# Pacing and prefetch of the convolution tails for token tiles 2 and 3, and the output projection's operand stream split into a start part and a main part

A Trainium2 kernel in Tile, reviewed for correctness before it was run.

## The reference

~~~python
import math
import jax, jax.numpy as jnp
from jax import lax
import numpy as np
D_MODEL = 1024
BATCH = 1
SEQ = 2048
DEPTH = 1
D_MIX = D_MODEL
HEAD_DIM = 64
N_Q_HEADS = 8
N_KV_HEADS = 2
Q_PER_KV = N_Q_HEADS // N_KV_HEADS
D_ATTN = N_Q_HEADS * HEAD_DIM
D_CONV = D_MIX - D_ATTN
CONV_WIDTH = 31
WINDOW = 128
BLOCK = 128
N_BUCKETS = 32
MAX_EXACT = N_BUCKETS // 2
MAX_DISTANCE = 128
D_FF = int(math.ceil(8 * D_MODEL / 3 / 256) * 256)
EPS = 1e-6
D_Q = N_Q_HEADS * HEAD_DIM
D_KV = N_KV_HEADS * HEAD_DIM
D_IN = D_Q + 2 * D_KV + 2 * D_CONV
kernel_name = "hymba_conformer_swa_sink_hybrid"
def rms_norm(x, g):
    xf = x.astype(jnp.float32)
    y = xf * lax.rsqrt(jnp.mean(xf * xf, axis=-1, keepdims=True) + EPS)
    return (y * g.astype(jnp.float32)).astype(x.dtype)
def layer_norm(x, g, b):
    xf = x.astype(jnp.float32)
    mu = jnp.mean(xf, axis=-1, keepdims=True)
    var = jnp.mean(jnp.square(xf - mu), axis=-1, keepdims=True)
    y = (xf - mu) * lax.rsqrt(var + EPS)
    return (y * g.astype(jnp.float32) + b.astype(jnp.float32)).astype(x.dtype)
def t5_causal_bucket(dist):
    is_small = dist < MAX_EXACT
    d = jnp.maximum(dist, 1).astype(jnp.float32)
    large = MAX_EXACT + (jnp.log(d / MAX_EXACT) / math.log(MAX_DISTANCE / MAX_EXACT)
                         * (N_BUCKETS - MAX_EXACT)).astype(jnp.int32)
    large = jnp.minimum(large, N_BUCKETS - 1)
    return jnp.where(is_small, dist, large)
def conformer_conv(u, conv_dw, conv_dw_b, conv_ln_g, conv_ln_b, w_conv_pw):
    a, gate = jnp.split(u, 2, axis=-1)
    h = a * jax.nn.sigmoid(gate)
    h = lax.conv_general_dilated(
        h, conv_dw[:, None, :].astype(h.dtype), window_strides=(1,),
        padding=[(CONV_WIDTH - 1, 0)],
        dimension_numbers=("NWC", "WIO", "NWC"),
        feature_group_count=D_CONV) + conv_dw_b
    h = jax.nn.silu(layer_norm(h, conv_ln_g, conv_ln_b))
    return h @ w_conv_pw
def sliding_window_attention(q, k, v, attn_sinks, rel_bias):
    B, S = q.shape[0], q.shape[1]
    nb = S // BLOCK
    qb = q.reshape(B, nb, BLOCK, N_KV_HEADS, Q_PER_KV, HEAD_DIM)
    pad = ((0, 0), (BLOCK, 0), (0, 0), (0, 0))
    kp, vp = jnp.pad(k, pad), jnp.pad(v, pad)
    def band(t):
        prev = t[:, :S].reshape(B, nb, BLOCK, N_KV_HEADS, HEAD_DIM)
        cur = t[:, BLOCK:].reshape(B, nb, BLOCK, N_KV_HEADS, HEAD_DIM)
        return jnp.concatenate([prev, cur], axis=2)
    kb, vb = band(kp), band(vp)
    scale = 1.0 / math.sqrt(HEAD_DIM)
    s = jnp.einsum("bnqhgd,bnkhd->bnhgqk", qb, kb).astype(jnp.float32) * scale
    qi = jnp.arange(BLOCK)[:, None]
    kj = jnp.arange(2 * BLOCK)[None, :]
    dist = qi + BLOCK - kj
    in_band = (dist >= 0) & (dist < WINDOW)
    bucket = t5_causal_bucket(jnp.maximum(dist, 0))
    bias = rel_bias.astype(jnp.float32)[bucket]
    bias = jnp.transpose(bias, (2, 0, 1)).reshape(N_KV_HEADS, Q_PER_KV, BLOCK, 2 * BLOCK)
    blk = jnp.arange(nb)[:, None, None]
    valid = in_band[None] & ((blk > 0) | (kj[None] >= BLOCK))
    s = jnp.where(valid[None, :, None, None], s + bias, -jnp.inf)
    sink = attn_sinks.astype(jnp.float32).reshape(N_KV_HEADS, Q_PER_KV, 1, 1)
    m = jnp.maximum(jnp.max(s, axis=-1, keepdims=True), sink)
    p = jnp.exp(s - m)
    denom = jnp.sum(p, axis=-1, keepdims=True) + jnp.exp(sink - m)
    p = (p / denom).astype(v.dtype)
    o = jnp.einsum("bnhgqk,bnkhd->bnqhgd", p, vb)
    return o.reshape(B, S, N_Q_HEADS * HEAD_DIM)
def setup_inputs(seed: int = 0) -> dict:
    key = jax.random.key(seed)
    ks = jax.random.split(key, 20)
    f = jnp.float32
    nrm = lambda k, shp, sc: jax.random.normal(k, shp, f) * sc
    gain = lambda k, n: 1.0 + 0.05 * jax.random.normal(k, (n,), f)
    return {
        "x": jax.random.normal(ks[0], (BATCH, SEQ, D_MODEL), f),
        "mix_pre_g": gain(ks[1], D_MODEL),
        "mix_post_g": gain(ks[2], D_MODEL),
        "ffn_pre_g": gain(ks[3], D_MODEL),
        "ffn_post_g": gain(ks[4], D_MODEL),
        "w_in": nrm(ks[5], (D_MODEL, D_IN), D_MODEL ** -0.5),
        "conv_dw": nrm(ks[6], (CONV_WIDTH, D_CONV), CONV_WIDTH ** -0.5),
        "conv_dw_b": nrm(ks[7], (D_CONV,), 0.02),
        "conv_ln_g": gain(ks[8], D_CONV),
        "conv_ln_b": nrm(ks[9], (D_CONV,), 0.02),
        "w_conv_pw": nrm(ks[10], (D_CONV, D_CONV), D_CONV ** -0.5),
        "attn_sinks": nrm(ks[11], (N_Q_HEADS,), 0.5),
        "rel_bias": nrm(ks[12], (N_BUCKETS, N_Q_HEADS), 0.5),
        "w_out": nrm(ks[13], (D_MIX, D_MODEL), D_MIX ** -0.5),
        "w_gate": nrm(ks[14], (D_MODEL, D_FF), D_MODEL ** -0.5),
        "w_up": nrm(ks[15], (D_MODEL, D_FF), D_MODEL ** -0.5),
        "w_down": nrm(ks[16], (D_FF, D_MODEL), D_FF ** -0.5),
    }
def reference(x, mix_pre_g, mix_post_g, ffn_pre_g, ffn_post_g, w_in, conv_dw, conv_dw_b,
              conv_ln_g, conv_ln_b, w_conv_pw, attn_sinks, rel_bias, w_out,
              w_gate, w_up, w_down):
    B, S, _ = x.shape
    h = x
    for _layer in range(DEPTH):
        hn = rms_norm(h, mix_pre_g)
        proj = hn @ w_in
        q = proj[..., :D_Q].reshape(B, S, N_Q_HEADS, HEAD_DIM)
        k = proj[..., D_Q:D_Q + D_KV].reshape(B, S, N_KV_HEADS, HEAD_DIM)
        v = proj[..., D_Q + D_KV:D_Q + 2 * D_KV].reshape(B, S, N_KV_HEADS, HEAD_DIM)
        u = proj[..., D_Q + 2 * D_KV:]
        attn_out = sliding_window_attention(q, k, v, attn_sinks, rel_bias)
        conv_out = conformer_conv(u, conv_dw, conv_dw_b, conv_ln_g, conv_ln_b, w_conv_pw)
        mixed = jnp.concatenate([attn_out, conv_out], axis=-1) @ w_out
        h = h + rms_norm(mixed, mix_post_g)
        hn = rms_norm(h, ffn_pre_g)
        ff = (jax.nn.silu(hn @ w_gate) * (hn @ w_up)) @ w_down
        h = h + rms_norm(ff, ffn_post_g)
    return h
_drawn_inputs = setup_inputs
def setup_inputs(seed=0):
    import zlib
    import numpy as np
    out = dict(_drawn_inputs(seed))
    spreads = {}
    factors = {'conv_ln_b': 3.676, 'attn_sinks': 8.0}
    for name, (base, spread) in spreads.items():
        noise = np.random.default_rng([zlib.crc32(name.encode()), seed]).standard_normal(out[name].shape)
        drawn = base * np.exp(spread * noise) if base else spread * noise
        out[name] = __import__('jax').numpy.asarray(drawn.astype(out[name].dtype))
    for name, factor in factors.items():
        out[name] = (out[name] * factor).astype(out[name].dtype)
    return out
~~~

## The kernel before

This version passed the check below.

Parts that the change does not touch are left out, as marked.

~~~python
import math
from contextlib import ExitStack
import numpy as np
import concourse.bacc as bacc
import concourse.bass as bass
import concourse.tile as tile
from concourse import bass_utils, mybir
from concourse._compat import with_exitstack
from concourse.masks import make_identity
F32 = mybir.dt.float32
F32R = mybir.dt.float32r
BF16 = mybir.dt.bfloat16
I8 = mybir.dt.int8
I32 = mybir.dt.int32
AF = mybir.ActivationFunctionType
ALU = mybir.AluOpType
PSUM = bass.MemoryType.PSUM
DRAM = bass.MemoryType.DRAM
S = 2048
D = 1024
DFF = 2816
P = 128
T = 512
NT = S // T
KC = D // P
NF = DFF // P
TAPS = 31
HALO = TAPS - 1
EPS = 1e-6
NEG = -1e30
@with_exitstack
def layer_kernel(ctx, tc, x, xT, cols, rows, sinks, relb, onehot, w_in, w_four, w_pw, w_out, w_gate, w_up, w_down, out):
    nc = tc.nc
    ctx.enter_context(nc.allow_non_contiguous_dma(reason="broadcast and skewed constant loads"))
    cst = ctx.enter_context(tc.tile_pool(name="cst", bufs=1))
    sb = ctx.enter_context(tc.tile_pool(name="sb", bufs=1))
    ps = ctx.enter_context(tc.tile_pool(name="ps", bufs=1, space=PSUM))
    dr = ctx.enter_context(tc.tile_pool(name="dr", bufs=1, space=DRAM))
# ... lines 39 to 43 left out
    BUFS = dict(x=4, p=4, wx=1, gb=2, hl=8, ql=4, chl=5, mid=4, mb=2, fa=4, at=2, fc=3, glu=2, g2=1, y2=1, yt=1, raw=2, w=6, vd=2)
    def t_(tag, shape, dt=F32):
        return sb.tile(list(shape), dt, tag=tag, name=nm(tag), bufs=BUFS[tag])
    def f4(tag, shape=(P, D)):
        return t_(tag, shape)
    def f2(tag, shape=(P, T)):
# ... lines 50 to 52 left out
    def sm(n, dt=F32):
        kind = "A" if lab[0][0] == "G" else lab[0][0]
        return sb.tile([P, 8], dt, tag="sm" + kind, name=nm("sm"), bufs={"C": 8, "W": 4}.get(kind, 16))[:, 0:n]
    def bank(tag, bufs):
        return ps.tile([P, T], F32, tag=tag, name=nm(tag), bufs=bufs)
# ... lines 58 to 63 left out
    def dve(op):
        def emit(*args, **kw):
# ... lines 66 to 68 left out
            elif pace["main"] is not None and pace["main"] is not pace["tied"]:
                tc.add_manual_dep(
# ... lines 71 to 83 left out
    lead_pe = [None]
    def mat(*args, **kw):
        r = nc.tensor.matmul(*args, **kw)
        if not inlane[0]:
# ... lines 88 to 96 left out
    def run_later():
        for item in later:
            item[0] -= 1
        while later and later[0][0] <= 0:
            later.pop(0)[1]()
    def split_w(raw, tag, low=None, made=False, on_pool=True):
        w = tag if not isinstance(tag, str) else hl(tag)
        if made:
# ... lines 105 to 110 left out
        return w
    def weight(src, low, made, raw=None, on_pool=True):
        if raw is None:
            raw = t_("raw", (P, 2, T))
            nc.sync.dma_start(raw, src)
        return [split_w(raw[:, n], "w", low[n], made, on_pool) for n in range(2)]
    def kweight(u, made, raw=None):
        hs = weight(w_in[u].rearrange("p (a b) -> p a b", a=2), lo_in[u], made, raw, False)
        return [(hs[k // 4][:, 0, (k % 4) * P : (k % 4 + 1) * P], hs[k // 4][:, 1, (k % 4) * P : (k % 4 + 1) * P]) for k in range(KC)]
    def rsqrt(ssq, n, mean_over, beside_taps=True):
        v = sm(n)
        y = sm(n)
# ... lines 123 to 149 left out
    def after_first(first, r, how=mybir.DependencyClass.NoSync):
        tc.add_manual_dep(
# ... lines 152 to 155 left out
        )
    def three(o, pairs, first=True, last=True):
        n = 3 * len(pairs)
        i = 0
# ... lines 160 to 163 left out
    lo_in = dr.tile([2 * KC - 2, 2, P, T], F32, name="lo_in")
    lo_out = dr.tile([2, KC, P, T], F32, name="lo_out")
    ident = cst.tile([P, P], F32, name="ident")
    make_identity(nc, ident)
    NCOL = cols.shape[1]
    colt = cst.tile([P, NCOL], F32, name="colt")
    nc.sync.dma_start(colt, cols)
    junk = cst.tile([P, D], BF16, name="junk")
# ... lines 172 to 182 left out
    ones = cst.tile([P, 1], F32, name="ones")
# ... lines 184 to 192 left out
    lnh = cst.tile([P, 8], F32, name="lnh")
    vts(lnh, colt[:, 20:28], 0.5, None, ALU.mult)
    snk = cst.tile([P, 8], F32, name="snk")
    nc.sync.dma_start(snk, sinks.partition_broadcast(P))
    nsnk = cst.tile([P, 8], F32, name="nsnk")
    vts(nsnk, snk, -1.0, None, ALU.mult)
    mixT = dr.tile([KC, P, S], F32, name="mixT")
    h_scr = dr.tile([S, D], F32, name="h_scr")
    w_join = dr.tile([4, P, D], F32, name="w_join")
    neg = cst.tile([P, 1], F32, name="neg")
    nc.vector.memset(neg, NEG)
    upper = cst.tile([P, P], I8, name="upper")
# ... lines 205 to 208 left out
    kz = cst.tile([P, 2, P + T], F32R, name="kz")
    nc.gpsimd.memset(kz[:, :, 0:P].bitcast(F32), 0.0)
    vtok = cst.tile([P, 5, P], F32, name="vtok")
    glu_scr = dr.tile([4, P, S], F32, name="glu_scr")
    hn_scr = dr.tile([S, D], F32, name="hn_scr")
    y_scr = dr.tile([4, P, S], F32, name="y_scr")
# ... lines 215 to 239 left out
    def sum_squares(t, xs):
# ... lines 241 to 249 left out
        return acc
    def norm_x(t, xs, acc):
        lab[0] = f"A{t}"
        bank_of = mm if t else ct
# ... lines 254 to 287 left out
    def stage_a(t, hn, done_with, hooks, post=None):
        L = f"A{t}"
# ... lines 290 to 411 left out
    def stage_b(t):
        L = f"B{t}"
# ... lines 414 to 474 left out
        def back(b):
# ... lines 476 to 482 left out
            for g in range(2):
                lab[0] = L
                hs = slice(4 * g, 4 * g + 4)
                vtt(pr[:, hs], pr[:, hs], rd[:, hs].unsqueeze(2).to_broadcast([P, 4, P]), ALU.mult)
                pg = f4("p", (P, 2, T))
                o = tr()
                for i in range(4):
                    nc.tensor.transpose(o[:, i * P : (i + 1) * P], pr[:, 4 * g + i], ident)
                freed(act(pg[:, 1], o, AF.Copy))
                if not first:
# ... lines 493 to 500 left out
                    )
                pt.append(pg)
                yield 0.9
            yield YP
            lab[0] = L
            o = tr()
            lead = None
            for kb in (1,) if first else (0, 1):
                for g in (1, 0):
                    sl = slice(64 * g, 64 * g + 64)
                    r = mat(o[sl], vtok[:, b + 1, sl] if kb else vd[:, sl], pt[g][:, kb], start=first or kb == 0, stop=kb == 1)
                    if lead is None:
                        lead = r
# ... lines 514 to 517 left out
            tc.cur_priority = pq
            at = f2("at")
            freed(act(at, o, AF.Copy))
            c0 = t * T + b * P
            nc.scalar.dma_start(
                mixT[0:4, :, c0 : c0 + P].rearrange("c p t -> p c t"), at.rearrange("p (c t) -> p c t", c=4)
            )
            yield 1.8
# ... lines 526 to 536 left out
    def conv_in(t, c):
        n = T if t < 2 else 2 * T
        g = (t_("glu", (P, 544)) if t < 2 else t_("g2", (P, HALO + 2 * T)))[:, 0 : HALO + n]
        if t == 0:
            nc.vector.memset(g[:, 0:HALO], 0.0)
            nc.sync.dma_start(g[:, HALO:], glu_scr[c, :, 0:T])
        else:
            nc.sync.dma_start(g, glu_scr[c, :, t * T - HALO : t * T + n])
        y = f2("fc") if t < 2 and c % 2 else t_("y2", (P, 2 * T))[:, 0:n]
        vts(y, g[:, 0:n], dwh[:, c, 0:1], dwb[:, c : c + 1], ALU.mult, ALU.add)
        return g, y
    def turner(yts, ycs, bank_of):
        def turn(c):
            b = bank_of()
            for s in range(4):
                nc.tensor.transpose(b[:, s * P : (s + 1) * P], ycs[c][:, s * P : (s + 1) * P], ident)
            n = 4 // len(yts)
            for i, yt in enumerate(yts):
                act(yt[:, :, c * P : (c + 1) * P], b[:, i * n * P : (i + 1) * n * P].rearrange("p (s c) -> p s c", c=P), AF.Copy)
        return turn
    def stage_taps(t):
        L = f"C{t}"
        n = T if t < 2 else 2 * T
        for c in range(4):
            while f"g{t if t < 2 else 3}{c}" not in started:
                yield None
            lab[0] = L
            g, y = conv_in(t, c)
            for j in range(1, TAPS):
                stt(y, g[:, j : j + n], dwh[:, c, j : j + 1], y, ALU.mult, ALU.add)
                yield 0.68 if t < 2 else 1.28
                lab[0] = L
            nc.sync.dma_start(y_scr[c, :, t * T : t * T + n], y)
            yield 0.68
    def stage_tail(t, bank_of=ct, sink=None, held=lambda c: False):
        L = f"C{t}"
        lab[0] = L
        if sink:
            yts = [t_("mid", (P, 2, 4 * P)) for _ in range(2)]
        else:
            yts = [t_("yt", (P, 4, 4 * P))]
        ycs = []
        turn = turner(yts, ycs, bank_of)
        for c in range(4):
            lab[0] = L
            y = f2("fc")
            nc.sync.dma_start(y, y_scr[c, :, t * T : (t + 1) * T])
            ycs.append(y)
            turn(c)
            yield 0.5
        lab[0] = L
        rows_ = [yt[:, s] for yt in yts for s in range(yt.shape[1])]
        mv = sm(8).rearrange("p (s a) -> p s a", a=2)
        for s in range(4):
            st = sm(6)
            nc.vector.bn_stats(st, rows_[s])
            nc.vector.bn_aggr(mv[:, s], st)
        r = rsqrt(mv[:, :, 1], 4, 1.0, False)
        nmr = sm(4)
        stt(nmr, mv[:, :, 0], -1.0, r, ALU.mult, ALU.mult)
        yield YL
        lab[0] = L
        for s in range(4):
            act(rows_[s], rows_[s], AF.Identity, scale=r[:, s : s + 1], bias=nmr[:, s : s + 1])
        for c in range(4):
            b = bank_of()
            for s in range(4):
                nc.tensor.transpose(b[:, s * P : (s + 1) * P], rows_[s][:, c * P : (c + 1) * P], ident)
            th = f2("fc")
            act(th, b, AF.Tanh, scale=lnh[:, c : c + 1], bias=lnh[:, 4 + c : 5 + c])
            v = f2("fc")
            act(v, b, AF.Identity, scale=ln_g[:, c : c + 1], bias=ln_b[:, c : c + 1])
            stt(v, th, 1.0, v, ALU.add, ALU.mult)
            nc.sync.dma_start(mixT[4 + c, :, t * T : (t + 1) * T], v)
            started.add(f"v{t}{c}")
            while held(c):
                yield None
            if sink:
                sink(c, v)
            yield 2
            lab[0] = L
    spare = []
    def spare_tile():
        if not spare:
            spare.append(t_("mb", (P, 2, T)))
        return spare[0]
    def stage_join():
        lab[0] = "J0"
        srcs = [w_out[4 + k].rearrange("p (a b) -> p a b", a=2) for k in range(4)]
        srcs += [w_pw[2 * m : 2 * m + 2].rearrange("m p t -> p m t") for m in range(2)]
        raws = {}
        def load(i):
            if i < len(srcs):
                lab[0] = "J0"
                raws[i] = spare_tile() if i % 2 else f4("wx", (P, 2, T))
                nc.sync.dma_start(raws[i], srcs[i])
        load(0)
        load(1)
        yield JL
        right = []
        for k in range(4):
            for n in range(2):
                lab[0] = "J0"
                right.append(split_w(raws[k][:, n], "mid" if k < 2 else "chl", on_pool=False))
            yield JS
            load(k + 2)
            yield JS
        for mp in range(2):
            lab[0] = "J0"
            pair_ = t_("yt", (P, 2, 2, T), F32R)
            left = [split_w(raws[4 + mp][:, m], pair_[:, m], on_pool=False).rearrange("p a (k c) -> p a k c", c=P) for m in range(2)]
            yield 2
            for m in range(2):
                for n in range(2):
                    lab[0] = "J0"
                    o = ct()
                    three(o, [((left[m][:, 0, k], left[m][:, 1, k]), (right[2 * k + n][:, 0], right[2 * k + n][:, 1])) for k in range(4)])
                    z = f2("fa")
# ... lines 655 to 659 left out
    def stage_x():
        lab[0] = "X0"
        rel = cst.tile([32, 8], F32, name="rel")
        nc.sync.dma_start(rel, relb)
        oh = f2("fa", (P, 2 * P))
        nc.sync.dma_start(oh[0:32], onehot)
        pb = tr()
        mat(pb[0:8, 0 : 2 * P], rel, oh[0:32], start=True, stop=True)
        bs = f2("fa", (P, 2 * P))
        nc.vector.tensor_copy(bs[0:8], pb[0:8, 0 : 2 * P])
        b_scr = dr.tile([8, 2 * P], F32, name="b_scr")
# ... lines 671 to 683 left out
        for n in range(2):
            o = tr()
            mat(o, flip, up[:, 4 * n : 4 * n + 4].rearrange("p h k -> p (h k)"), start=True, stop=True)
            nc.vector.tensor_copy(t[:, 4 * n : 4 * n + 4].rearrange("p h k -> p (h k)"), o)
        bias.append(t)
        yield 0.1
    def ss(s):
        return slice((s % 4) * P, (s % 4 + 1) * P)
    def block_half(acc, units, n, first, L, bank_of, s0=0):
        cs = slice(n * T, (n + 1) * T)
        for i in range(len(acc)):
            s = i + s0
            lab[0] = L
            o = bank_of()
            three(o, [((a[s // 4][:, 0, ss(s)], a[s // 4][:, 1, ss(s)]), (w[:, 0], w[:, 1])) for a, w in units])
            if first:
                act(acc[i][:, cs], o, AF.Copy)
            else:
                vtt(acc[i][:, cs], acc[i][:, cs], o, ALU.add)
            yield 0.65 * len(units)
    def load_gb(row):
        gb = []
        for n in range(2):
            t = f2("gb")
            nc.sync.dma_start(t, rows[row, n * T : (n + 1) * T].partition_broadcast(P))
            gb.append(t)
        return gb
    def post_scale(acc, gb, r):
        for n in range(2):
            cs = slice(n * T, (n + 1) * T)
            tied(stt(acc[:, cs], acc[:, cs], r, gb[n], ALU.mult, ALU.mult))
    def stage_w(w, spill, G, atag, htag, mtag, bank_of, norm=None):
        L = f"W{w}"
        lab[0] = L
        acc = [f4(atag) for _ in range(4)]
        def operand(m):
            a = hl(htag)
# ... lines 721 to 723 left out
        def acts(gi, ms=None):
            return [operand(m) for m in ms or load(gi)]
        stage = spare_tile() if w == 1 else None
        def load(gi):
            ms = []
            pair_ = stage if w else t_("wx", (P, 2, T)) if gi == 0 else None
            for c in range(G * gi, G * gi + G):
                ms.append(pair_[:, c % 2] if pair_ is not None else f2(mtag))
                nc.sync.dma_start(ms[-1], mixT[c, :, w * T : (w + 1) * T])
            return ms
        first = load(0)
        if w == 0:
            yield 5.0
            lab[0] = L
        nxt = acts(0, first)
        for gi in range(KC // G):
            aa = nxt
            for n in range(2):
                lab[0] = L
                more = gi + 1 < KC // G
                if n == 0 and more:
                    if G * gi + G == 4:
                        ld.until(f"C{w}")
                        lab[0] = L
                    rows_next = load(gi + 1)
                if n == 1 and more:
                    nxt = acts(gi + 1, rows_next)
                src = w_out[2 * gi : 2 * gi + 2] if gi < 2 else w_join[2 * gi - 4 : 2 * gi - 2]
                ws = weight(src[:, :, n * T : (n + 1) * T].rearrange("c p t -> p c t"),
                            lo_out[n, 2 * gi : 2 * gi + 2], w > 0, on_pool=False)
                yield from block_half(acc, list(zip(aa, ws)), n, gi == 0, L, bank_of)
        last = norm_w(w, spill, acc, mtag)
        if norm:
            norm(last)
        else:
            yield from last
    def row_sums(ws, ma):
        n0, n1 = [slice(w * T, (w + 1) * T) for w in ws]
        def sums(c, a22):
            lab[0] = f"W{ws[0]}"
            a, b = [t_("chl", (P, 2, T)) for _ in range(2)]
            nc.sync.dma_start(a, mixT[c::4, :, n0].rearrange("j p t -> p j t"))
            nc.sync.dma_start(b[:, 0], mixT[c, :, n1])
            (a11, a12), (a21, s3) = [(t[:, 0], t[:, 1]) for t in (a, b)]
            for to, o, p_, op, q_ in ((1, s3, a11, ALU.subtract, a21), (2, a21, a21, ALU.add, a22),
                                      (0, a11, a21, ALU.subtract, a11), (3, a12, a12, ALU.subtract, a11)):
                vtt(o, p_, q_, op)
                nc.sync.dma_start(ma[to, c], o)
        return sums
    def stage_v(ws, ma, mb_, accs, gbs):
        L = f"W{ws[0]}"
        lab[0] = L
        banks = [tr(), tr(), tr(), ct()]
        for acc, tag in zip(accs, ("mid", "chl")):
            acc += [f4(tag) for _ in range(4)]
        n0, n1 = slice(0, T), slice(T, D)
        cols_ = [slice(w * T, (w + 1) * T) for w in ws]
        stage = t_("yt", (P, 2, 2, T))
        steps = [(ty, c) for ty in range(7) for c in range(4)]
        rawa, rawb, opsd = {}, {}, {}
        def left(ty, c):
            if ty < 2:
                return mixT[4 * ty + c : 4 * ty + c + 2, :, cols_[0]]
            if ty == 4:
                return mixT[4 + c : 6 + c, :, cols_[1]]
            return ma[{2: 0, 3: 1, 5: 2, 6: 3}[ty], c : c + 2]
        def right(ty, c):
            if ty in (0, 1, 6):
                return (w_join if ty else w_out)[c : c + 2, :, n1 if ty == 6 else n0]
            return mb_[{2: 1, 3: 2, 4: 3, 5: 0}[ty], c : c + 2]
        def load(h):
            if 2 * h < len(steps):
                lab[0] = L
                rb = t_("raw", (P, 2, T))
                nc.sync.dma_start(rb, right(*steps[2 * h]).rearrange("j p t -> p j t"))
                ra = stage[:, h % 2]
                nc.sync.dma_start(ra, left(*steps[2 * h]).rearrange("j p t -> p j t"))
                for j in range(2):
                    rawa[2 * h + j], rawb[2 * h + j] = ra[:, j], rb[:, j]
        def split(i):
            if i < len(steps):
                lab[0] = L
                b = split_f(rawb[i], hl("w"))
                lo(rawb.pop(i), b, False)
                a = split_f(rawa[i], hl("ql"))
                lo(rawa.pop(i), a, False)
                opsd[i] = a, b
        def after(ty, b):
            lab[0] = L
            o = banks[b]
            (c11, c12), (c21, c22) = [(acc[b][:, n0], acc[b][:, n1]) for acc in accs]
            u1, u2 = c21, c12
            if ty == 0:
                act(u1, o, AF.Copy)
            elif ty == 1:
                nc.vector.tensor_copy(c11, o)
                act(o, u1, AF.Copy)
            elif ty == 2:
                act(u2, o, AF.Copy)
            elif ty == 3:
                vtt(c22, o, u2, ALU.subtract)
            elif ty == 4:
                nc.vector.tensor_copy(c21, o)
                act(o, u2, AF.Copy)
            elif ty == 5:
                vtt(c22, c22, o, ALU.add)
            else:
                act(c12, o, AF.Copy)
        load(0)
        load(1)
        yield 8.0
        for i in range(3):
            split(i)
        load(2)
        yield 2.0
        for i, (ty, c) in enumerate(steps):
            split(i + 3)
            if i % 2 == 0:
                load(i // 2 + 3)
            if i == len(steps) - 4:
                lab[0] = L
                gbs += load_gb(0)
            for b in range(4):
                lab[0] = L
                (a, w) = opsd[i]
                ah, al = a[:, 0, ss(b)], a[:, 1, ss(b)]
                for z, (p_, q_) in enumerate(((ah, w[:, 0]), (ah, w[:, 1]), (al, w[:, 0]))):
                    mat(banks[b], p_, q_, start=i == 0 and z == 0, stop=c == 3 and z == 2, skip_group_check=True)
                if c == 3:
                    after(ty, b)
                yield 0.69
            del opsd[i]
    def norm_w(w, spill, acc, mtag, gb=None):
        L = f"W{w}"
        lab[0] = L
        gb = gb or load_gb(0)
        ssq = sm(4)
        for s in range(4):
            act(junk, acc[s], AF.Square, accum_out=ssq[:, s : s + 1])
            yield 0.5
            lab[0] = L
        r = rsqrt(ssq, 4, D, False)
        yield 3
        lab[0] = L
        ssq2 = sm(4)
        for s in range(4):
            lab[0] = L
            post_scale(acc[s], gb, r[:, s : s + 1])
            r0 = w * T + s * P
            if s == (2 if mtag == "fa" else 0):
                xt = f4("wx")
                nc.sync.dma_start(xt, x[r0 : r0 + P])
                vtt(acc[s], xt, acc[s], ALU.add)
            else:
                for n in range(2):
                    cs = slice(n * T, (n + 1) * T)
                    xt = f2(mtag if s == 1 or w > 1 else "fa")
                    nc.sync.dma_start(xt, x[r0 : r0 + P, cs])
                    vtt(acc[s][:, cs], xt, acc[s][:, cs], ALU.add)
            nc.sync.dma_start(h_scr[r0 : r0 + P], acc[s])
            act(junk, acc[s], AF.Square, accum_out=ssq2[:, s : s + 1])
            if s == 2:
                flags.add("root")
# ... lines 887 to 892 left out
        for s in range(4):
            act(acc[s], acc[s], AF.Copy, scale=r2[:, s : s + 1])
        if spill:
            yield 2.0
            lab[0] = L
            for s in range(4):
                r0 = w * T + s * P
                nc.sync.dma_start(hn_scr[r0 : r0 + P], acc[s])
        yield 0.1
        hns[w] = acc
    hns = {}
    def load_cols(w, k, tag):
# ... lines 905 to 912 left out
    OPTAG = {
        0: dict(B11=["x"] * 4, B21=["hl"] * 4, T1=["mid", "mid", "mb", "mb"], T2=["ql"] * 4, T3=["p"] * 4,
                T4=["yt", "yt", "mid", "mid"], B22=["hl"] * 4),
        2: dict(B11=["ql"] * 4, B21=["mid"] * 4, T1=["hl"] * 4, T2=["hl"] * 4, T3=["x"] * 4,
                T4=["yt", "yt", "mb", "mb"], B22=["p"] * 4),
    }
    COLTAG = {0: ["fc", "at", "fc", "at"], 2: ["fc", "at", "fc", "at"]}
# ... lines 920 to 925 left out
    def op_tile(ws, ops, n, k, spare):
        tag = OPTAG[ws[0]][n][k]
        if tag == "yt":
            if "yt" not in spare:
                spare["yt"] = t_("yt", (P, 2, 2, T), F32R)
            w = spare["yt"][:, k]
        else:
            w = hl(tag)
        ops.setdefault(n, []).append(w)
        return w
    def stage_h_plain(ws, ops, n, off):
        L = f"H{ws[0]}"
        for k in range(4):
            lab[0] = L
            b = turned(ws[0], k + off, tr if ws[0] else ct, COLTAG[ws[0]][k] if ws[0] else "fa")
            u = f2("gb") if ws[0] else t_("chl", (P, 2, T))[:, 0]
            act(u, b, AF.Copy, scale=g_ffn[:, k + off : k + off + 1])
            nc.scalar.dma_start(hT[ws[0] // 2][k + off], u)
# ... lines 944 to 947 left out
    def stage_h_sums(ws, ops):
        L = f"H{ws[0]}"
# ... lines 950 to 978 left out
    STEPS = [("A", "A11", "B11"), ("C", "S1", "T1"), ("B", "S2", "T2"), ("A", "A12", "B21"),
             ("B", "S3", "T3"), ("C", "S4", "B22"), ("B", "A22", "T4")]
    MATS = [(src, pr) for pr in range(NF // 2) for src in (w_gate, w_up)]
# ... lines 982 to 988 left out
    def stage_pre(ws, ops, mid, keep):
        PRE, two = PRES[ws[0]], TWO[ws[0]]
        L = f"F{ws[0]}"
# ... lines 992 to 994 left out
        raws, wops, kept, seeded = {}, {}, {}, {}
        def load(q):
            if q < len(seq) and q % 2 == 0:
                lab[0] = L
# ... lines 999 to 1006 left out
        def fetch(q):
            if stored(q):
                lab[0] = L
                kept[q] = f2("gb")
                nc.sync.dma_start(kept[q], keep[seq[q][0] if q < len(seq) else 0])
        def split(q):
            if q < len(seq):
                lab[0] = L
# ... lines 1015 to 1057 left out
    def stage_p1(ws, ops, mid, keep):
        PRE = PRES[ws[0]]
        L = f"F{ws[0]}"
# ... lines 1061 to 1087 left out
        kept = {}
        def split(q):
            if q < len(todo):
                m, j, i, n = todo[q]
# ... lines 1092 to 1189 left out
    def quarters(lo_, hi_):
        return [w[:, n * T : (n + 1) * T] for w in (lo_, hi_) for n in range(2)]
    def finish(L, gb, jobs, pool=True):
        lab[0] = L
        n_ = len(jobs)
# ... lines 1195 to 1212 left out
    def stage_p2(ws, am, td, last=False):
        L = f"G{ws[0]}"
# ... lines 1215 to 1219 left out
        LAST = 6 if last else 0
        nn = len(steps) - LAST
        def source(ty, pr):
# ... lines 1223 to 1225 left out
            return td[{2: 1, 3: 2, 4: 3, 5: 0}[ty], pr]
        def load(i):
            if i < len(steps):
                lab[0] = L
# ... lines 1230 to 1239 left out
                if pr % 2 == 0:
                    rb = t_("raw" if last and i <= nn else "mb", (P, 2, T))
                    for j in range(min(2, npr - pr)):
                        issue(nc.sync.dma_start(rb[:, j], source(ty, pr + j)))
                        rawb[i + j] = rb[:, j]
        def split(i):
            if i < len(steps):
                lab[0] = L
# ... lines 1248 to 1274 left out
        def scale_even(h):
            for b in (2 * h, 2 * h + 1):
# ... lines 1277 to 1280 left out
                yield 4.0
        def after(ty, b):
            lab[0] = L
            o = banks[b]
# ... lines 1285 to 1319 left out
        N = 3 if last else 2
# ... lines 1321 to 1324 left out
        for i in range(nn):
            ty, pr = steps[i]
            if i + N + 1 < nn + (LAST > 0):
                load(i + N + 1)
            if i + N < nn + (LAST > 0):
                split(i + N)
            if last and nn - EARLY - 3 <= i < nn - EARLY + LAST - 4:
                load(i + EARLY + 4)
            if last and nn - EARLY <= i < nn - EARLY + LAST - 1:
                split(i + EARLY + 1)
            for b in range(4):
                lab[0] = L
                chain(i, b, ty == 0 and pr == 0, pr == npr - 1)
                if pr == npr - 1:
                    after(ty, b)
                yield 0.69
            del opsd[i]
        if not last:
            return
        hts, stored_last = [], [None]
        for b in range(4):
            hts.append(f4("chl"))
            nc.sync.dma_start(hts[b], h_scr[rows_of(b, 0)])
        for b in range(4):
            lab[0] = L
            for i in range(nn, len(steps)):
                chain(i, b, False, i == len(steps) - 1)
            ssq = sm(1)
            act(junk[:, 0:T], banks[b], AF.Square, scale=D**-0.5, accum_out=ssq)
            g = f2("fa")
            gained = vtt(g, banks[b], gbs[1], ALU.mult)
            if b:
                after_first(stored_last[0], gained)
# ... lines 1358 to 1366 left out
    def since(lane, name, dt):
        return name in lane.done and clk[0] >= lane.done[name] + dt
    class Lane:
        def __init__(self, rate, lag):
            self.lag = lag
            self.rate = rate
            self.rates = {}
            self.items = []
            self.credit = 0.0
            self.done = {}
            self.hold = lambda: False
        def add(self, name, gen, needs=None):
            self.items.append((name, gen, needs))
        def pump(self, dt):
            if self.hold():
                return
            self.credit = min(self.credit + dt * self.rate, 6.0)
            while self.items and self.credit > 0:
                name, gen, needs = self.items[0]
                self.rate = self.rates.get(name, self.rate)
                if needs and not needs():
                    self.credit = 0.0
# ... lines 1389 to 1391 left out
                paced[0] = self.lag > 0
                inlane[0] = True
                try:
                    c = next(gen)
                    self.credit = 0.0 if c is None else self.credit - c
                except StopIteration:
                    self.done[name] = clk[0]
                    self.items.pop(0)
                tc.cur_priority = p0
                paced[0] = False
                inlane[0] = False
        def until(self, name):
            while name not in self.done:
                assert self.items, name
                n, gen, needs = self.items[0]
                assert not needs or needs(), n
                was = inlane[0]
                inlane[0] = True
                for c in gen:
                    assert c is not None
                inlane[0] = was
                self.done[n] = clk[0]
                self.items.pop(0)
    RC0, RC1, RC2, RC3, RW0, RW, RB, LC = 0.7, 1.1, 0.35, 0.9, 1.7, 1.25, 0.8, 100
    TAPS0 = 6
    NWARM = 9
    FILL = (1, 1, 1, 0, 0, 0, 0, 0)
    CS = 10
    YC = 3
    YP = 1.5
    YL = 12
    RT = 0.47
    NS = 12
    AHEAD = 3
    PRES = {0: 20, 2: 16}
    TWO = {0: 0, 2: 0}
    POOL_LO = (3, 6)
    PRE_S0, PRE_S2 = 22, 16
    H1, H2, H3, H4 = 0, 4, 7, 11
    NH = 24
    EARLY = 12
    JL, JS = 10, 2
    lb = Lane(RB, 0)
    lc = Lane(RC0, LC)
    lw = Lane(RW0, 0)
    lf = Lane(1.2, 0)
    lh = Lane(1.2, 0)
    lt = Lane(RT, 0)
    ld = Lane(2.0, 0)
    lanes = [lb, lc, lw, ld, lf, lh, lt]
    lh.rates = {"N1": 1.2, "S0": 0.9, "H0": 1.2}
    lc.rates = {"T0": RC0, "T1": RC1, "T2": RC2}
    lw.rates = {"W0": RW0, "C2": 2.0, "V": RW}
    def run(gen):
        for c in gen:
            clk[0] += c
            for lane in lanes:
                lane.pump(c)
    def mark(gen, name):
        for c in gen:
            yield c
            started.add(name)
    lb.add("X", stage_x(), lambda: "x1" in started)
    lw.add("W0", stage_w(0, True, 2, "x", "hl", "fa", mm), lambda: "A3" in started and "J" in ld.done)
    TGA = [["hl"] * 8, ["mid"] * 4 + ["chl"] * 4, ["hl"] * 8, ["mid"] * 4 + ["hl"] * 4]
    xa = {}
    warm = ct()
    for _ in range(NWARM):
        mat(warm[:, 0:P], ident, ident, start=True, stop=True)
    hn_a = {0: split_x(0, x0, None, range(KC))}
    for t in range(3):
        lc.add(f"T{t}", stage_taps(t))
    ld.add("J", stage_join(), lambda: "A2" in started)
    for t in range(2):
        ld.add(f"C{t}", stage_tail(t), lambda t=t: since(lc, f"T{t}", CS))
    for t in range(NT):
        hooks = {}
        if t + 1 < NT:
# ... lines 1470 to 1489 left out
            if t < 2:
                hooks.update({(9 if t == 0 else 8) + i: lambda i=i, f=pair_of: f(i) for i in range(4)})
        run(mark(stage_a(t, hn_a[t], (lambda n: lb.until(f"{n}{t-1}")) if t else (lambda n: None), hooks,
                         None if t else norm_x(0, x0, sum_squares(0, x0))), f"A{t}"))
        for n, part in zip((f"S{t}", f"B{t}"), stage_b(t)):
            lb.add(n, part)
        if t == 2:
            hn_a[t + 1] += split_x(t + 1, xa[t + 1][0], xa[t + 1][2], range(4, KC))
    lw.until("W0")
    mids = [dr.tile([7, NF // 2, P, T], F32, name=f"mids{i}") for i in range(2)]
    hT = [dr.tile([KC, P, T], F32, name=f"hT{i}") for i in range(2)]
    td = dr.tile([4, NF // 2, P, T], F32, name="td")
    keeps = [dr.tile([PRES[2 * i], P, T], F32, name=f"keeps{i}") for i in range(2)]
    ws, ops = (0, 1), {}
    for n, off in (("B11", 0), ("B21", 4)):
        lh.add(n + ".0", stage_h_plain(ws, ops, n, off), lambda: since(lw, "W0", NH))
    run(stage_w(1, True, 2, "mid", "hl", "fc", mm, norm=lambda g: lh.add("N1", g)))
    lc.rates["T2"] = RC3
    lc.hold = lambda: "root" in flags or f"P0.{PRE_S0}" in started and "S0" not in lh.done
    lh.add("S0", stage_h_sums(ws, ops), lambda: f"P0.{PRE_S0}" in started and "B3" in lb.done)
    run(stage_pre(ws, ops, mids[0], keeps[0]))
    vs = [dr.tile([4, 4, P, T], F32, name=f"vs{i}") for i in range(2)]
    todo = [(quarters(w_down[2 * i], w_down[2 * i + 1]), td, i) for i in range(NF // 2)]
    todo += [(quarters(w_out[i], w_join[i]), vs[1], i) for i in range(4)]
    lt.add("TS", stage_tsums(todo, "G0"))
    lc.rates["T2"] = RC2
    run(stage_p1(ws, ops, mids[0], keeps[0]))
    lt.until("TS")
    ws, ops = (2, 3), {}
    accs, gbv = ([], []), []
    over = lambda: since(lc, "T2", CS)
    lw.add("C2", stage_tail(2), over)
    ld.add("C3", stage_tail(3, tr, row_sums(ws, vs[0]), lambda c: f"v2{c}" not in started), over)
    lw.add("V", stage_v(ws, *vs, accs, gbv), lambda: "C3" in ld.done)
    for w in ws:
        lw.add(f"N{w}", norm_w(w, True, accs[w - 2], "at", gbv))
    lw.add("B11.2", stage_h_plain(ws, ops, "B11", 0))
    run(stage_p2((0, 1), mids[0], td))
    lw.until("N3")
    lh.add("B21.2", stage_h_plain(ws, ops, "B21", 4), lambda: since(lw, "N3", NS))
    lh.add("S2", stage_h_sums(ws, ops), lambda: f"P2.{PRE_S2}" in started)
    run(stage_pre(ws, ops, mids[1], keeps[1]))
    lf.until("E0.3")
    run(stage_p1(ws, ops, mids[1], keeps[1]))
    run(stage_p2(ws, mids[1], td, True))
def _bucket_onehot():
    d = np.arange(P)
    df = np.maximum(d, 1).astype(np.float32)
    large = 16 + (np.log(df / np.float32(16)) / np.float32(math.log(8)) * np.float32(16)).astype(np.int32)
    bucket = np.where(d < 16, d, np.minimum(large, 31))
    oh = np.zeros((32, 2 * P), np.float32)
    i = np.arange(2 * P - 1)
    oh[bucket[(P - 1 - i) % P], i] = 1.0
    return oh
def kernel(x, mix_pre_g, mix_post_g, ffn_pre_g, ffn_post_g, w_in, conv_dw, conv_dw_b,
           conv_ln_g, conv_ln_b, w_conv_pw, attn_sinks, rel_bias, w_out,
           w_gate, w_up, w_down):
    f = lambda a: np.asarray(a)
    cc = np.ascontiguousarray
    col = lambda a, n: f(a).reshape(n, P).T
    cols = cc(np.concatenate([
        col(mix_pre_g, 8), col(ffn_pre_g, 8), col(conv_dw_b, 4), col(conv_ln_g, 4), col(conv_ln_b, 4),
# ... lines 1552 to 1557 left out
    units += [512 + ar, 640 + ar]
    pair = lambda i: np.concatenate([64 * i + np.arange(64), 64 * (4 + i) + np.arange(64)])
    units += [pair(i) for i in range(4)]
    wi = f(w_in)[:, np.concatenate(units)]
# ... lines 1562 to 1583 left out
    aps = [nc.dram_tensor(n, a.shape, F32, kind="ExternalInput").ap() for n, a in args]
    out = nc.dram_tensor("out", (S, D), F32, kind="ExternalOutput").ap()
    with tile.TileContext(nc, schedule_with_timeline_sim=True) as tc:
        layer_kernel(tc, *aps, out)
    nc.finalize()
# ... lines 1589 to 1591 left out
~~~

## The change

The change smooths the stretch in which the second half's convolution tails and seven-product output projection run beside the first half's down projection. The tails for tiles 2 and 3 prefetch each `y_scr` row one step ahead and are spread out by a `PACE` table. `stage_v` is split into `begin`, which loads and splits the first operands while the tails still run, and `go`, which takes the banks and accumulators and runs the 28 steps. Its left-operand staging moves from `yt` to the `g2` and `y2` slots that the taps leave free.

~~~diff
--- before.py
+++ after.py
@@ -576,15 +576,21 @@
         else:
             yts = [t_("yt", (P, 4, 4 * P))]
         ycs = []
         turn = turner(yts, ycs, bank_of)
+        ahead, step_, rest_, back_ = PACE[t > 1]
+        def load(c):
+            lab[0] = L
+            if c < 4:
+                ycs.append(f2("at" if sink else "fc"))
+                nc.sync.dma_start(ycs[c], y_scr[c, :, t * T : (t + 1) * T])
+        if ahead:
+            load(0)
+            yield ahead
         for c in range(4):
-            lab[0] = L
-            y = f2("fc")
-            nc.sync.dma_start(y, y_scr[c, :, t * T : (t + 1) * T])
-            ycs.append(y)
+            load(c + 1 if ahead else c)
             turn(c)
-            yield 0.5
+            yield step_
         lab[0] = L
         rows_ = [yt[:, s] for yt in yts for s in range(yt.shape[1])]
         mv = sm(8).rearrange("p (s a) -> p s a", a=2)
         for s in range(4):
@@ -593,9 +599,9 @@
             nc.vector.bn_aggr(mv[:, s], st)
         r = rsqrt(mv[:, :, 1], 4, 1.0, False)
         nmr = sm(4)
         stt(nmr, mv[:, :, 0], -1.0, r, ALU.mult, ALU.mult)
-        yield YL
+        yield rest_
         lab[0] = L
         for s in range(4):
             act(rows_[s], rows_[s], AF.Identity, scale=r[:, s : s + 1], bias=nmr[:, s : s + 1])
         for c in range(4):
@@ -612,9 +618,9 @@
             while held(c):
                 yield None
             if sink:
                 sink(c, v)
-            yield 2
+            yield back_
             lab[0] = L
     spare = []
     def spare_tile():
         if not spare:
@@ -771,15 +777,11 @@
                 nc.sync.dma_start(ma[to, c], o)
         return sums
     def stage_v(ws, ma, mb_, accs, gbs):
         L = f"W{ws[0]}"
-        lab[0] = L
-        banks = [tr(), tr(), tr(), ct()]
-        for acc, tag in zip(accs, ("mid", "chl")):
-            acc += [f4(tag) for _ in range(4)]
         n0, n1 = slice(0, T), slice(T, D)
         cols_ = [slice(w * T, (w + 1) * T) for w in ws]
-        stage = t_("yt", (P, 2, 2, T))
+        banks = []
         steps = [(ty, c) for ty in range(7) for c in range(4)]
         rawa, rawb, opsd = {}, {}, {}
         def left(ty, c):
             if ty < 2:
@@ -795,9 +797,9 @@
             if 2 * h < len(steps):
                 lab[0] = L
                 rb = t_("raw", (P, 2, T))
                 nc.sync.dma_start(rb, right(*steps[2 * h]).rearrange("j p t -> p j t"))
-                ra = stage[:, h % 2]
+                ra = (t_("g2", (P, HALO + 2 * T)) if h % 2 else t_("y2", (P, 2 * T)))[:, 0 : 2 * T].rearrange("p (j t) -> p j t", j=2)
                 nc.sync.dma_start(ra, left(*steps[2 * h]).rearrange("j p t -> p j t"))
                 for j in range(2):
                     rawa[2 * h + j], rawb[2 * h + j] = ra[:, j], rb[:, j]
         def split(i):
@@ -828,32 +830,39 @@
             elif ty == 5:
                 vtt(c22, c22, o, ALU.add)
             else:
                 act(c12, o, AF.Copy)
-        load(0)
-        load(1)
-        yield 8.0
-        for i in range(3):
-            split(i)
-        load(2)
-        yield 2.0
-        for i, (ty, c) in enumerate(steps):
-            split(i + 3)
-            if i % 2 == 0:
-                load(i // 2 + 3)
-            if i == len(steps) - 4:
-                lab[0] = L
-                gbs += load_gb(0)
-            for b in range(4):
-                lab[0] = L
-                (a, w) = opsd[i]
-                ah, al = a[:, 0, ss(b)], a[:, 1, ss(b)]
-                for z, (p_, q_) in enumerate(((ah, w[:, 0]), (ah, w[:, 1]), (al, w[:, 0]))):
-                    mat(banks[b], p_, q_, start=i == 0 and z == 0, stop=c == 3 and z == 2, skip_group_check=True)
-                if c == 3:
-                    after(ty, b)
-                yield 0.69
-            del opsd[i]
+        def begin():
+            load(0)
+            load(1)
+            yield 8.0
+            for i in range(3):
+                split(i)
+                yield 1.0
+            load(2)
+        def go():
+            lab[0] = L
+            banks.extend([tr(), tr(), tr(), ct()])
+            for acc, tag in zip(accs, ("mid", "chl")):
+                acc += [f4(tag) for _ in range(4)]
+            for i, (ty, c) in enumerate(steps):
+                split(i + 3)
+                if i % 2 == 0:
+                    load(i // 2 + 3)
+                if i == len(steps) - 4:
+                    lab[0] = L
+                    gbs.extend(load_gb(0))
+                for b in range(4):
+                    lab[0] = L
+                    a, w = opsd[i]
+                    ah, al = a[:, 0, ss(b)], a[:, 1, ss(b)]
+                    for z, (p_, q_) in enumerate(((ah, w[:, 0]), (ah, w[:, 1]), (al, w[:, 0]))):
+                        mat(banks[b], p_, q_, start=i == 0 and z == 0, stop=c == 3 and z == 2, skip_group_check=True)
+                    if c == 3:
+                        after(ty, b)
+                    yield 0.69
+                del opsd[i]
+        return begin(), go()
     def norm_w(w, spill, acc, mtag, gb=None):
         L = f"W{w}"
         lab[0] = L
         gb = gb or load_gb(0)
@@ -1418,9 +1427,9 @@
     FILL = (1, 1, 1, 0, 0, 0, 0, 0)
     CS = 10
     YC = 3
     YP = 1.5
-    YL = 12
+    PACE = (0, 0.5, 12, 2), (5.0, 2.5, 14, 3.5)
     RT = 0.47
     NS = 12
     AHEAD = 3
     PRES = {0: 20, 2: 16}
@@ -1440,9 +1449,10 @@
     ld = Lane(2.0, 0)
     lanes = [lb, lc, lw, ld, lf, lh, lt]
     lh.rates = {"N1": 1.2, "S0": 0.9, "H0": 1.2}
     lc.rates = {"T0": RC0, "T1": RC1, "T2": RC2}
-    lw.rates = {"W0": RW0, "C2": 2.0, "V": RW}
+    lw.rates = {"W0": RW0, "V0": 2.0, "C2": 1.0, "V": RW}
+    ld.rates = {"C3": 1.0}
     def run(gen):
         for c in gen:
             clk[0] += c
             for lane in lanes:
@@ -1517,11 +1527,13 @@
     lt.until("TS")
     ws, ops = (2, 3), {}
     accs, gbv = ([], []), []
     over = lambda: since(lc, "T2", CS)
-    lw.add("C2", stage_tail(2), over)
+    v0, v1 = stage_v(ws, *vs, accs, gbv)
+    lw.add("V0", v0, over)
+    lw.add("C2", stage_tail(2))
     ld.add("C3", stage_tail(3, tr, row_sums(ws, vs[0]), lambda c: f"v2{c}" not in started), over)
-    lw.add("V", stage_v(ws, *vs, accs, gbv), lambda: "C3" in ld.done)
+    lw.add("V", v1, lambda: "C3" in ld.done)
     for w in ws:
         lw.add(f"N{w}", norm_w(w, True, accs[w - 2], "at", gbv))
     lw.add("B11.2", stage_h_plain(ws, ops, "B11", 0))
     run(stage_p2((0, 1), mids[0], td))
~~~

## The check

The check is the build for the chip, then a run in the instruction-level simulator with its race detector on. The run must end, and the outputs must be finite and agree with the reference within bounds. The ways it can end:

A. it passes
B. a data race: two accesses to the same memory (SBUF, PSUM or DRAM) that nothing orders, a PSUM bank conflict among them
C. a semaphore race: a wait that different increments can meet, or an increment or clear that is not ordered with a wait and can change what the wait sees
D. deadlock or hang: instructions wait on each other for ever, whether the build finds the cycle, the simulator stops, or the run times out
E. NaN or inf turns up in an output or on the way
F. wrong values: finite, but they differ from the reference by more than the check allows
G. a read of memory that was never written or still holds another tile's data, or an access out of bounds
H. the build refuses the kernel: no space, an operand or instruction that the hardware rules do not allow, or a check of the builder such as low-precision accumulation
I. the chip stops the program with an error

## The review, before the run

**Order of the early loads against the tails (least trusted).** The lane `lw` is a FIFO: `lw.add("V0", v0, over)` comes first, then `lw.add("C2", stage_tail(2))`. `pump` only looks at `items[0]`, so every statement of `begin()` is emitted before the first statement of `stage_tail(2)`. That includes the closing `load(2)`, which runs on the `next` that ends the generator.

What the three loads read, with `steps = [(ty, c) for ty in range(7) for c in range(4)]` and `ws = (2, 3)`:
- `load(0)` uses `steps[0] = (0, 0)`, so the left source is `mixT[0:2, :, 1024:1536]`. These are attention rows, written by stage B of tile 2 long before.
- `load(1)` uses `steps[2] = (0, 2)`, so it reads `mixT[2:4]` at the same columns. Also safe.
- `load(2)` uses `steps[4] = (1, 0)`. `left` returns `mixT[4*1+0 : 6, :, cols_[0]]`, that is `mixT[4:6, :, 1024:1536]`.

The only visible writer of rows 4 to 7 is `nc.sync.dma_start(mixT[4 + c, :, t * T : (t + 1) * T], v)` in `stage_tail`. For columns 1024:1536 that is C2 with c = 0 and 1. C2 has not been emitted, so dependency tracking sees a read followed by a later write. It makes C2's store wait for this load, never the reverse. C3 writes only columns 1536:2048.

In the old version `V` as a whole waited for `"C3" in ld.done`, and C3 is itself held by `v2{c}`, so the same load came after the store. The gate now covers only `go()`, and `load(2)` sits on the wrong side of it.

`mixT` is a scratch DRAM tile with no initialisation of that region. The simulator holds NaN there. `split(4)` and `split(5)` in `go()` would turn those bytes into stationary operands for steps 4 and 5. All four banks would be poisoned and, through `c11`, so would output rows 1024 to 1535. This does not depend on timing.

**Kind of failure.** The order is fixed by a dependency, so this is not a race. The first wrong event is a DMA read of never-written DRAM. If only the later consumers are tested, the same fault shows as NaN.

**`g2` and `y2` reuse.** Each has one slot. `over` requires T2 to be finished, and T2 is the last visible user. Even h uses `y2` and odd h uses `g2`. `load(2)` reuses `y2` after splits 0 and 1 have read it, and `load(3)` follows `split(3)`. Both slices hold 1024 elements, matching [P, 2, T]. Safe.

**`raw`, `w`, `ql`.** `raw` has 2 slots: the third load follows splits 0 and 1. At most four operand pairs are live against `w=6` and `ql=4`, as before. T2's `ql` tiles belong to the p1 that has already been emitted. No slot cycle found.

**`at` and `fc`.** C3's prefetch keeps two `at` tiles live, with two slots. C2 keeps two `fc` loads live. While C3 holds one `v`, C2 needs `th` and `v`, which makes three of three. `yt` now serves C2 alone in this stretch.

**PSUM.** `banks.extend([tr(), tr(), tr(), ct()])` is still taken after C3 is done. The `start` flag is set only on the first product per bank, as before.

**Python scoping.** `gbs.extend` avoids making `gbs` local, `acc` is local to `go`, and `PACE` is bound before the generators run. Safe.

**Lane progress.** C2 now costs about 43 clock units at rate 1.0, plus about 6 for V0. The p2 main loop, if it runs about 77 steps, gives about 212 units. That should leave room for `V` before `lw.until("N3")` tests its gate, though T2's end time is not visible.

Chances: A 0.03, B 0.02, C 0.01, D 0.03, E 0.35, F 0.03, G 0.51, H 0.01, I 0.01.

Forecast: G.

## The result

The version produced NaN or inf.

~~~text
NonfiniteError: mixT_111 has 131072 nan elements, 100%
~~~

## The repair

A later version passed the same check. Against the failing version:

~~~diff
--- before.py
+++ after.py
@@ -832,20 +832,21 @@
             else:
                 act(c12, o, AF.Copy)
         def begin():
             load(0)
             load(1)
             yield 8.0
             for i in range(3):
                 split(i)
                 yield 1.0
+        def go():
             load(2)
-        def go():
+            yield 3.0
             lab[0] = L
             banks.extend([tr(), tr(), tr(), ct()])
             for acc, tag in zip(accs, ("mid", "chl")):
                 acc += [f4(tag) for _ in range(4)]
             for i, (ty, c) in enumerate(steps):
                 split(i + 3)
                 if i % 2 == 0:
                     load(i // 2 + 3)
                 if i == len(steps) - 4:
~~~

## Why

**Cause.** `stage_v` used to be one generator, added with the gate `"C3" in ld.done`. The change split it in two. `begin` became `V0`, added as `lw.add("V0", v0, over)`, and `go` kept the old gate. `begin` ends with `load(2)`, which therefore lost the gate it needed.

**What `load(2)` reads.** `load(h)` takes `steps[2 * h]`. The steps run over `ty` and then over four values of `c`, so `steps[4]` is `(1, 0)`. For `ty < 2`, `left` returns `mixT[4 * ty + c : 4 * ty + c + 2, :, cols_[0]]`. With `ws = (2, 3)` that is rows 4 and 5, token columns 1024 to 1535.

The visible writer of those bytes is `nc.sync.dma_start(mixT[4 + c, :, t * T : (t + 1) * T], v)` in `stage_tail(2)`, at c = 0 and 1.

**Order of events.** `pump` works on `self.items[0]` only, and `lw` holds `V0` before `C2`. All of `begin`, `load(2)` included, is emitted before the first statement of `stage_tail(2)`. The dependency tracker sees a read and, later in code order, a write of the same bytes. It can make the store wait for the load, but never the load for the store. So the load always finds memory that nothing has written, which the simulator fills with NaN.

**The message.** The source of the load is 2 × 128 × 512 = 131072 elements. The tool reports `mixT_111 has 131072 nan elements, 100%`, so every element of a read of that size is NaN.

Other `mixT` reads of the same size do not fit:
- `load(0)` and `load(1)` read rows 0 to 3, which the attention stage of tile 2 has written.
- `mixT[c::4, :, n0]` in `row_sums` takes row c and row c + 4. Row c is an attention row, so the read could not be wholly NaN for that reason.
- The later loads in `go` are emitted only after `C3` is done.

**The repair.** Moving `load(2)` from the end of `begin` to the start of `go` is the cure. `go` is added behind `C2` in the same FIFO and waits for `"C3" in ld.done`. C3 is also held at each c by `lambda c: f"v2{c}" not in started`, and that flag is set after C2's store for that c. The store is then earlier in code order, and the load depends on it. The check is not merely silenced: the load now reads the intended data.

The added `yield 3.0` gives the load some lane time before the first step. It plays no part in removing the NaN. The two early loads that stay in `begin` take their left operands from attention rows and their right operands from the input `w_out`, and needed no change.

**Not settled.** The message does not name the reading instruction. That it is `load(2)` follows from size, content and order. How far the NaN would have travelled beyond this read was not run.

## On a chip

Yes: the load is ordered before the store that should feed it, so steps 4 and 5 of the output projection would use whatever bytes the DRAM scratch held, so the values could be wrong without any error from this ordering. This rests on the code order; nothing shown says what those bytes would be on a chip.

## The review in hindsight

The review found the cause: it worked `load(2)` out to `mixT[4:6, :, 1024:1536]`, saw that `lw` emits `V0` wholly before `C2`, and noted that the old gate now covers only `go()`. The message has exactly that size. The repair moves exactly that call.

It then chose another letter. The step was "The first wrong event is a DMA read of never-written DRAM", taken to mean a report of an unwritten read. The review had itself written "The simulator holds NaN there". Memory marked by a NaN fill can show up as non-finite content when it is read, as it did here, so the two statements together pointed at E. The 0.35 given to E shows that the doubt was left open.

One smaller claim should be read as a least extent, not as a limit. The poisoning was put at "output rows 1024 to 1535". The later feed-forward stages work on tiles 2 and 3 as a pair with sums of operands (`T1`, `T2` and so on), and the lines that form those sums are left out, so whether the NaN would also reach other rows was not established.

## What to carry to other kernels

When a gated generator is split into an early part and a gated part, list for every load in the early part the exact slice it reads and the statement that writes it. The early part may keep only loads whose writers are emitted earlier. A dependency tracker that works from code order does not repair a read emitted before its producer: it orders the write after the read, and the wrong order is then the same on every run. Prefetch depth matters here, because the first two loads were safe and only the third crossed into rows not yet produced.
